# A change to a kernel

A Trainium2 kernel in raw Bass. Each change is traced through the code before it is run; then its result is given, and at the end why.

## The inputs

From the reference program:

~~~python
D_MODEL = 1024
BATCH = 1
SEQ = 512
DEPTH = 1
HEAD_DIM = 64
FOX_HEADS = 8
SB_HEADS = 4
POOL_GROUPS = 4
POOL_WINDOWS = (2, 4, 8, 16)
POOL_GROUP_DIM = 64
FOX_W = FOX_HEADS * HEAD_DIM
SB_W = SB_HEADS * HEAD_DIM
POOL_W = POOL_GROUPS * POOL_GROUP_DIM
D_MIX = FOX_W + POOL_W + SB_W
Q_BLOCK = 128
EPS = 1e-6
NEG = -1e30
IN_SPLITS = (
    FOX_W, FOX_W, FOX_W, FOX_W,
    FOX_HEADS,
    POOL_W, POOL_W,
    SB_W, SB_W, SB_W, SB_W,
)
D_IN = sum(IN_SPLITS)
PLE_DIM = 256
MIX_WIDTH = D_MODEL
ATTN_WIDTH = MIX_WIDTH // 2
CONV_WIDTH = MIX_WIDTH - ATTN_WIDTH
V_DIM = 64
NOPE_DIM = 64
ROPE_DIM = 32
N_ATTN_HEADS = ATTN_WIDTH // V_DIM
Q_RANK = D_MODEL // 4
KV_RANK = D_MODEL // 4
N_CONV_GROUPS = 8
CONV_K = 3
IN_COLS = Q_RANK + KV_RANK + ROPE_DIM + 3 * CONV_WIDTH
D_FF = ((8 * D_MODEL // 3 + 255) // 256) * 256
ROPE_THETA = 10000.0
_drawn_inputs = setup_inputs
def setup_inputs(seed=0):
    out = dict(first_inputs(seed))
    for name, value in second_inputs(seed + 1).items():
        if name != "x":
            out[name + "_2"] = value
    return out
def setup_inputs(seed=0):
    import zlib
    import numpy as np
    out = dict(_drawn_inputs(seed))
    spreads = {}
    factors = {'norm_g': 3.305,
     'q_norm_g': 31.107,
     'k_norm_g': 28.742,
     'pool_scale': 21.964,
     'ple_norm_2': 121.162,
     'mix_pre_norm_2': 8.0,
     'q_norm_2': 8.0,
     'kv_norm_2': 8.0,
     'attn_group_norm_2': 64.0,
     'conv_group_norm_2': 64.0,
     'mix_post_norm_2': 61.913,
     'ffn_pre_norm_2': 45.378,
     'ffn_post_norm_2': 63.124}
    for name, (base, spread) in spreads.items():
        noise = np.random.default_rng([zlib.crc32(name.encode()), seed]).standard_normal(out[name].shape)
        drawn = base * np.exp(spread * noise) if base else spread * noise
        out[name] = __import__('jax').numpy.asarray(drawn.astype(out[name].dtype))
    for name, factor in factors.items():
        out[name] = (out[name] * factor).astype(out[name].dtype)
    return out
~~~

## The kernel

This version passes the check below. Parts that the changes do not touch are left out, as marked.

~~~python
from contextlib import ExitStack
import numpy as np
import concourse.bass as bass
from concourse import mybir
P = 128
F32 = mybir.dt.float32
F32R = mybir.dt.float32r
BF16 = mybir.dt.bfloat16
I32 = mybir.dt.int32
ALU = mybir.AluOpType
ACT = mybir.ActivationFunctionType
AX_X = mybir.AxisListType.X
LOG_EXP = "natural_log_exp_and_others"
S, D = 512, 1024
T = S // P
KD = D // P
HD = 64
FOX_H, SB_H, MLA_H = 8, 4, 8
ROPE, HALF = 32, 16
QK2 = HD + ROPE
RANK = 256
SF_W = SB_H * HD + FOX_H
LQ_W = RANK + ROPE
# ... lines 24 to 30 left out
KERNEL = 3
# ... lines 32 to 39 left out
CH, NCH = {}, 0
for _name, _n in CHUNKS:
    CH[_name] = NCH
# ... lines 43 to 53 left out
def psum_tiles():
    tiles = {}
    for k in range(KD):
        tiles["h1", k] = (4 + k % 4, "dve", None)
    def group(name, banks, drainer, width_chunks, n=T):
        for t in range(n):
            chunk = CH[width_chunks[0]] + width_chunks[1] if t == n - 1 else None
            tiles[name, t] = (banks[t % len(banks)], drainer, chunk)
# ... lines 62 to 73 left out
            n += 1
    for name in ("sq", "sk"):
        for i in range(2):
            tiles[name, i] = (SIDE[i], "dve", CH[name] + i)
    for t in range(T):
# ... lines 79 to 96 stand in the diff
    tiles["krT", 0] = (0, "act", None)
    for t in range(T):
        for g in range(2):
            tiles["uq", t, g] = (2 * t + g, "act", CH["uq"] + 1 if (t, g) == (T - 1, 1) else None)
    for i in range(4):
        tiles["uk", i] = (i, "act", CH["uk"] if i == 3 else None)
    tiles["ssc", 0] = (7, "dve", None)
# ... lines 104 to 120 left out
                tiles["h3", 2 * t + n] = (4 + n, "dve", None)
    for n in range(4, 2 * T):
        tiles["h3", n] = (n, "dve", None)
# ... lines 124 to 139 left out
def tile_counts(tiles):
    full, drained, before, out = 0, {"act": 0, "dve": 0, "dve_last": 0}, {}, {}
    for key, (bank, drainer, chunk) in tiles.items():
        if chunk is None:
            full += 1
        drained[drainer] += 1
        own = (drainer, drained[drainer])
        out[key] = (bank, ("tile", full) if chunk is None else ("chunk", chunk + 1), before.get(bank), own)
        before[bank] = own
    return out
def hybrid_kernel(nc, x_d, w_d, cols_d, pos_d, wpool_d, pt_d, gains_d, out_d):
    tiles = tile_counts(psum_tiles())
    with ExitStack() as ctx:
        def sb(name, shape, dt=F32):
            return ctx.enter_context(nc.sbuf_tensor(name, shape, dt))
        def sem(name):
            return ctx.enter_context(nc.semaphore(name))
        x = sb("x", [P, T, D])
        h = sb("h", [P, 2, D])
        aT_hi = sb("aT_hi", [P, KD, S], F32R)
        aT_lo = sb("aT_lo", [P, KD, S], F32R)
        raw = sb("raw", [P, RAW, CW])
        w_hi = sb("w_hi", [P, SLOTS, CW], F32R)
        w_lo = sb("w_lo", [P, SLOTS, CW], F32R)
# ... lines 164 to 169 stand in the diff
        ident = sb("ident", [P, P])
        ident_b = sb("ident_b", [P, P], BF16)
        mask_le = sb("mask_le", [P, P], BF16)
        mask_lt = sb("mask_lt", [P, P], BF16)
        neg_tri = sb("neg_tri", [P, P])
        neg_one = sb("neg_one", [P, P])
        ones = sb("ones", [P, 1])
# ... lines 177 to 181 left out
        stat = sb("stat", [P, 4, 64])
# ... lines 183 to 185 left out
        bank = [ctx.enter_context(nc.psum_tensor(f"bank{i}", [P, 512], F32)) for i in range(8)]
# ... lines 187 to 227 left out
        y2 = [ar(5124 + t * D, D) for t in range(T - 1)] + [ar(18436, D)]
        act = ar(0, NF, S)
        sg_t = ar(11264, 2, S)
        emb = ar(12288, T, D)
        pe_raw = ar(2048, 2, S)
# ... lines 233 to 239 stand in the diff
        pt_in = sem("pt_in")
        rows_laid, c_rows_in = sem("rows_laid"), sem("c_rows_in")
        out_stored = sem("out_stored")
        masks_made, ident_made = sem("masks_made"), sem("ident_made")
        w_half, r_made, R_made = sem("w_half"), sem("r_made"), sem("R_made")
        gate_scaled, gate_made = sem("gate_scaled"), sem("gate_made")
        slot_free = sem("slot_free")
        hi_made, hi_shared, w_split, w_used = sem("hi_made"), sem("hi_shared"), sem("w_split"), sem("w_used")
        tile_full = sem("tile_full")
        drained = {"act": sem("drained_act"), "dve": sem("drained_dve"), "dve_last": sem("drained_dve_last")}
        sq_done = sem("sq_done")
        ms_made = sem("ms_made")
        rs_made = sem("rs_made")
        h_made, h_hi = sem("h_made"), sem("h_hi")
# ... lines 254 to 264 left out
        mix_hi, mix_lo = sem("mix_hi"), sem("mix_lo")
        x_new = sem("x_new")
        lat_scaled, roped, conv_c, conv_y, sq_y = (sem("lat_scaled"), sem("roped"), sem("conv_c"), sem("conv_y"),
                                                   sem("sq_y"))
        sqs_made = sem("sqs_made")
        group_rsqrt, y2_made = sem("group_rsqrt"), sem("y2_made")
# ... lines 271 to 274 left out
        def full(eng, key):
            kind, n = tiles[key][1]
            eng.wait_ge(tile_full if kind == "tile" else w_used, n)
        def tbank(key):
            return bank[tiles[key][0]]
# ... lines 280 to 309 left out
        def _(pool):
# ... lines 311 to 331 left out
            def split_halves(c, s):
                pool.wait_ge(raw_in[s], 16)
                for half in range(2):
                    at = slice(half * 512, (half + 1) * 512)
                    hi = nc.gpsimd.tensor_scalar(w_hi[:, s, at], raw[:, s, at], 1.0, 1.0, ALU.mult, ALU.mult)
                    hi.then_inc(hi_made if half else w_half, 1)
                    pool.wait_ge(hi_made if half else w_half, 1)
                    lo = nc.gpsimd.tensor_tensor(w_lo[:, s, at], raw[:, s, at], w_hi[:, s, at].bitcast(F32),
                                                 ALU.subtract)
                    lo.then_inc(w_split if half else w_half, 1)
            def split(c, s, shared, first=False, skipped=0):
# ... lines 343 to 353 left out
                for half in range(2):
                    at = slice(half * 512, (half + 1) * 512)
                    lo = nc.gpsimd.tensor_tensor(w_lo[:, s, at], raw[:, r, at], w_hi[:, s, at].bitcast(F32),
# ... lines 357 to 376 left out
        def _(pe):
            mm = nc.tensor.matmul
            def bank_free(key):
                before = tiles[key][2]
                if before is not None:
                    pe.wait_ge(drained[before[0]], before[1])
            def chunk(c):
                pe.wait_ge(w_split, c + 1)
                return w_hi[:, c % SLOTS, :], w_lo[:, c % SLOTS, :]
            def three(out, st_hi, st_lo, mv_hi, mv_lo, start, stop):
                mm(out, st_hi, mv_hi, start=start, stop=False)
                mm(out, st_hi, mv_lo, start=False, stop=False)
                return mm(out, st_lo, mv_hi, start=False, stop=stop)
            def left(k, t):
                return aT_hi[:, k, t * P:(t + 1) * P], aT_lo[:, k, t * P:(t + 1) * P]
            def weights_moving(keys, chunks, width, k0=0, rows=0, ready=None, late=None, before_last=None):
                def step(n, t, parts):
                    c, ks = chunks[n]
                    hi, lo = parts
                    if n == 0:
                        bank_free(keys[t])
                        if ready:
                            ready(t)
                    for kk, k in enumerate(ks):
                        at = slice(kk * width, (kk + 1) * width)
                        st = left(k0 + k, t)
                        end = n == len(chunks) - 1 and kk == len(ks) - 1
                        last = three(tbank(keys[t])[:, 0:width], st[0], st[1], hi[:, at], lo[:, at],
                                     start=(n == 0 and kk == 0), stop=end)
                    if t == T - 1:
                        last.then_inc(w_used, 1)
                    elif n == len(chunks) - 1:
                        last.then_inc(tile_full, 1)
                whole = len(chunks) - rows
                together = T - 1 if late else T
                for n in range(whole):
                    parts = chunk(chunks[n][0])
                    if late and n == whole - 1:
                        late()
                    for t in range(together):
                        step(n, t, parts)
                if late:
                    for n in range(whole):
                        step(n, T - 1, chunk(chunks[n][0]))
                for t in range(T if rows else 0):
                    if before_last and t == T - 1:
                        before_last()
                    for n in range(whole, len(chunks)):
                        step(n, t, chunk(chunks[n][0]))
            def weights_still(key, c):
                hi, lo = chunk(c)
# ... lines 428 to 432 left out
            def turn(out, in_):
                return nc.tensor.transpose(out, in_, ident[:, :])
            def turn_rows(name, src, ready, base, tiles_of=range(T)):
                for n in range(2 * tiles_of[0], 2 * tiles_of[-1] + 2):
                    t, half = n // 2, n % 2
                    if half == 0:
                        pe.wait_ge(ready, base + t + 1)
                    bank_free((name, n))
                    for b in range(4):
                        last = turn(tbank((name, n))[:, b * P:(b + 1) * P], src(t, 4 * half + b))
                    last.then_inc(tile_full, 1)
            def h_tile(t, k):
                return h[:, t % 2, k * P:(k + 1) * P]
            split_tiles = [0]
            def left_row():
                base = split_tiles[0]
                split_tiles[0] += 2 * T
                return lambda t: pe.wait_ge(mix_lo, base + 2 * (t + 1))
            def left_ready(n=2 * T):
                split_tiles[0] += n
                pe.wait_ge(mix_lo, split_tiles[0])
            pairs = [(0, (0, 1)), (1, (2, 3)), (2, (4, 5)), (3, (6, 7))]
# ... lines 455 to 463 left out
            def fq_step(t, k, last_of=None):
                at = slice(k % 2 * S, (k % 2 + 1) * S)
                st = left(k, t)
# ... lines 467 to 577 left out
            def sqk_piece(m):
                key = (("sq", 0), ("sq", 1), ("sk", 0), ("sk", 1))[m // KD]
                k = m % KD
                hi, lo = chunk(CH["sq"] + m // KD)
# ... lines 582 to 625 left out
            def out1_step(key, t, n, ks, start, end):
                hi, lo = chunk(CH["out1"] + n)
                if start:
                    bank_free((key, t))
                for kk, k in enumerate(ks):
                    st = left(k, t)
                    at = slice(kk * S, (kk + 1) * S)
                    last = three(tbank((key, t))[:, :], st[0], st[1], hi[:, at], lo[:, at], start=(start and kk == 0),
                                 stop=(end and kk == len(ks) - 1))
                if t == T - 1:
                    last.then_inc(w_used, 1)
                elif end:
                    last.then_inc(tile_full, 1)
# ... lines 639 to 658 left out
            sb_values(3)
            out1_beside(3)
            pe.wait_ge(a_made, SB_H * T)
            for n in range(2):
                for t in range(T):
# ... lines 664 to 681 stand in the diff
            pe.wait_ge(lat_scaled, 1)
            for i in range(4):
                bank_free(("latT", i))
                src = lat_q if i < 2 else lat_kv
                for t in range(T):
                    last = turn(tbank(("latT", i))[:, t * P:(t + 1) * P], src[:, t, (i % 2) * P:(i % 2 + 1) * P])
                last.then_inc(tile_full, 1)
# ... lines 689 to 692 left out
            last.then_inc(tile_full, 1)
            for k in range(2):
                left_ready(1)
                hi, lo = chunk(CH["uq"] + k)
                for t in range(T):
                    for g in range(2):
# ... lines 699 to 701 left out
                        st = left(k, t)
# ... lines 703 to 705 left out
                        if (t, g) == (T - 1, 1):
                            last.then_inc(w_used, 1)
                        elif k == 1:
                            last.then_inc(tile_full, 1)
            left_ready(2)
            hi, lo = chunk(CH["uk"])
            for i in range(4):
# ... lines 713 to 717 left out
                last.then_inc(w_used if i == 3 else tile_full, 1)
# ... lines 719 to 727 left out
            def out2c_piece(m):
                g, t, kk = m // 16, m // 4 % 4, m % 4
                key = ("out2c", g, t)
                hi, lo = chunk(CH["out2c"] + 2 * g + kk // 2)
                if kk == 0:
                    bank_free(key)
                st = left(4 + kk, t)
# ... lines 735 to 745 left out
            def out2a_block(t, g, k):
# ... lines 747 to 749 left out
                hi, lo = chunk(CH["out2a"] + 2 * g + k // 2)
                st = left(k, t)
                at = slice(k % 2 * 512, (k % 2 + 1) * 512)
                last = three(tbank(key)[:, :], st[0], st[1], hi[:, at], lo[:, at], start=(k == 0), stop=(k == 3))
                if t == T - 1 and k % 2:
                    last.then_inc(w_used, 1)
                elif k == 3:
                    last.then_inc(tile_full, 1)
# ... lines 758 to 763 left out
            for t in range(T):
# ... lines 765 to 767 left out
                if t == 0:
# ... lines 769 to 772 left out
                    last.then_inc(tile_full, 1)
            pe.wait_ge(p_split, 2)
            for t in range(T):
                for g in range(2):
                    hi, lo = chunk(CH["ple"] + g)
                    bank_free(("ple", g, t))
                    for k in range(2):
                        st = left(4 + k, t)
                        at = slice(k * S, (k + 1) * S)
                        last = three(tbank(("ple", g, t))[:, :], st[0], st[1], hi[:, at], lo[:, at], start=(k == 0),
# ... lines 783 to 789 stand in the diff
                for half in range(2):
                    cols_of = slice(half * 256, (half + 1) * 256)
                    for b in range(4):
                        hi, lo = chunk(CH["ffn"] + b)
# ... lines 794 to 800 stand in the diff
                                         aT_lo[:, k, cols_of], start=(k == 0), stop=(k == KD - 1))
                        if half:
                            last.then_inc(w_used, 1)
            def ffn_block(f, c):
                for b in range(4):
# ... lines 806 to 813 left out
                    last.then_inc(w_used, 1)
            def ffn_last(f, c):
                for b in range(2):
# ... lines 817 to 824 left out
                    last.then_inc(w_used, 1)
                pe.wait_ge(w_split, c + 4)
                pe.wait_ge(ffn_act, f)
                for k in range(KD):
                    for b in (2, 3):
# ... lines 830 to 833 left out
                        if k == KD - 1:
                            last.then_inc(w_used, 1)
# ... lines 836 to 884 left out
            def pgate_step(g, t, n, at=slice(0, S), key=None):
                key = key or ("pgate", g, t)
                hi, lo = chunk(CH["pgate"] + 4 * g + n)
# ... lines 888 to 891 left out
                for kk, k in enumerate(pairs[n][1]):
                    st = left(k, t)
# ... lines 894 to 907 left out
            for n in range(2, 4):
                for t in range(T):
# ... lines 910 to 912 left out
                    elif n == 3:
                        last.then_inc(tile_full, 1)
            for n in range(3):
                pgate_step(1, 0, n)
            pgate_step(1, 0, 3).then_inc(tile_full, 1)
            for t in range(1, T - 1):
                for n in range(4):
                    last = pgate_step(1, t, n)
                last.then_inc(tile_full, 1)
            for n in range(4):
                last = pgate_step(1, T - 1, n, slice(0, S // 2))
            last.then_inc(tile_full, 1)
            for n in range(4):
                pgate_step(1, T - 1, n, slice(S // 2, S), ("pgate", 2, T - 1)).then_inc(w_used, 1)
        @block.scalar
        def _(act_):
            A = nc.scalar.activation
            steps, rsq, order, sq = [0], [0], [0], [0]
            junk = PTf[:, 3072:4096]
            def own(ins):
                steps[0] += 1
                ins.then_inc(act_step, 1)
                act_.wait_ge(act_step, steps[0])
            def drain(key, ins):
                order[0] += 1
                assert tiles[key][3] == ("act", order[0]), key
                ins.then_inc(drained["act"], 1)
            def copy(out, in_, scale=1.0):
                return A(out, in_, ACT.Copy, scale=scale)
            def rsqrt(at):
                rsq[0] += 1
                act_.wait_ge(ms_made, rsq[0])
                own(A(stat[:, 2, at], stat[:, 1, at], ACT.Ln))
                A(stat[:, 2, at], stat[:, 2, at], ACT.Exp, scale=-0.5).then_inc(rs_made, 1)
            def squares(in_, at):
                if sq[0]:
                    act_.wait_ge(sq_done, sq[0])
                sq[0] += 1
# ... lines 951 to 966 stand in the diff
                    full(act_, (name, n))
                    split_hi(aT_hi[:, 4 * half:4 * half + 4, t * P:(t + 1) * P],
                             tbank((name, n))[:, :].rearrange("p (a b) -> p a b", b=P))
            act_.dma_start(g_col[:, :], gains_d[0, 0, :].rearrange("(k p) -> p k", p=P),
                            allow_slow_non_contiguous=True).then_inc(g_col_in, 16)
# ... lines 972 to 975 left out
            act_.wait_ge(g_col_in, 16)
# ... lines 977 to 987 left out
            def qk_rows(name, base):
                for t in range(T):
                    if base and t == 0:
                        act_.wait_ge(tile_full, tiles["qT", FOX_H // 2 - 1][1][1])
                    full(act_, (name, t))
                    copy(qk_raw[:, t, :], tbank((name, t))[:, :], stat[:, 3, t:t + 1]).then_inc(act_step, 1)
# ... lines 994 to 1001 left out
                    nc.scalar.sem_inc(drained["act"], 1)
            def heads_out(name, n, width, dst, scale=None):
                for i in range(n):
                    full(act_, (name, i))
                    drain((name, i), copy(dst[0:width, i, :], tbank((name, i))[0:width, :],
                                          1.0 if scale is None else scale))
            def pairs_out(name, dst, scale):
                for i in range(FOX_H // 2):
                    full(act_, (name, i))
                    copy(dst[0:HD, 2 * i, :], tbank((name, i))[0:HD, :], scale[0:HD])
                    drain((name, i), copy(dst[0:HD, 2 * i + 1, :], tbank((name, i))[HD:P, :], scale[HD:P]))
            act_.wait_ge(const_in, 48)
# ... lines 1014 to 1020 stand in the diff
                drain(("fv", t), copy(fv[:, t, :], tbank(("fv", t))[:, :], stat[:, 3, t:t + 1]))
            pairs_out("qT", q_aug, col("gq"))
            qk_rows("fk", T)
            rsqrt(slice(16, 48))
            for t in range(T):
                full(act_, ("sf", t))
                drain(("sf", t), copy(sf[:, t, :], tbank(("sf", t))[:, 0:SF_W], stat[:, 3, t:t + 1]))
# ... lines 1028 to 1047 left out
            def softmax_attention(base, heads, pair_out, beside):
                steps_ = heads * T
                for m in range(steps_ + 3):
                    if beside is not None:
                        beside(m)
                    if m < steps_:
# ... lines 1054 to 1058 left out
                        A(P_buf[:, n % 4, 0:kw], bank[n % 3][:, 0:kw], ACT.Exp, bias=negmax[:, n % 8:n % 8 + 1],
                          accum_out=esum[:, n % 8:n % 8 + 1]).then_inc(exped, 1)
# ... lines 1061 to 1074 left out
            act_.wait_ge(tile_full, tiles["y", 1][1][1])
# ... lines 1076 to 1094 left out
            act_.wait_ge(w_used, CH["sk"] + 2)
            mix_high(range(6))
            sb_logs(1)
            for i in range(SB_H):
                sb_weights(i)
                if i + 2 < SB_H:
# ... lines 1101 to 1119 stand in the diff
                full(act_, ("latT", i))
                split_hi(aT_hi[:, i, :], tbank(("latT", i))[:, :], col("gq2", i) if i < 2 else col("gkv2", i - 2))
            full(act_, ("krT", 0))
            own(copy(k2T[HD:QK2, 0, :], tbank(("krT", 0))[0:ROPE, :]))
            order[0] += 1
            assert tiles["krT", 0][3] == ("act", order[0])
            nc.scalar.sem_inc(drained["act"], 1)
            act_.wait_ge(w_used, CH["conv"] + 12)
            for j in range(4):
                split_hi(aT_hi[:, 4 + j, :], y[:, j, :], col("gc", j))
            for t in range(T):
                for g in range(2):
                    full(act_, ("uq", t, g))
                    drain(("uq", t, g), copy(q2[:, t, g * 384:(g + 1) * 384], tbank(("uq", t, g))[:, 0:384],
                                             QK2 ** -0.5))
            own(copy(k2T[HD:QK2, 1:, :], k2T[HD:QK2, 0:1, :].broadcast_to([ROPE, MLA_H - 1, S])))
            for i in range(4):
                full(act_, ("uk", i))
                own(copy(k2T[0:HD, 2 * i, :], tbank(("uk", i))[0:HD, :]))
                drain(("uk", i), copy(k2T[0:HD, 2 * i + 1, :], tbank(("uk", i))[HD:P, :]))
            rsqrt(slice(60, 64))
            for t in range(T):
                full(act_, ("uv", t))
                drain(("uv", t), copy(v2[:, t, :], tbank(("uv", t))[:, :]))
# ... lines 1144 to 1149 left out
            def out2c_out(m):
                if m % 4 == 0 and 0 < m <= 32:
                    g, t = (m // 4 - 1) // T, (m // 4 - 1) % T
                    if m == 4:
                        act_.wait_ge(group_rsqrt, 1)
# ... lines 1155 to 1164 stand in the diff
            act_.wait_ge(w_used, CH["out2c"] + 4)
            for k in range(2):
                copy(aT_hi[:, 4 + k, :], pe_raw[:, k, :]).then_inc(p_hi, 1)
            def weights_hi(c, s, used=None):
                act_.wait_ge(raw_in[s % RAW], (c - s % RAW) * (16 // RAW) + 16)
                if used is not None:
                    act_.wait_ge(w_used, used)
                copy(w_hi[:, s, :], raw[:, s % RAW, :]).then_inc(hi_shared, 1)
            def next_hi(c):
                weights_hi(c, c % SLOTS, used=c - 3)
            def ple_out(t):
                for g in range(2):
                    full(act_, ("ple", g, t))
                    drain(("ple", g, t), copy(emb[:, t, g * 512:(g + 1) * 512], tbank(("ple", g, t))[:, :]))
            def squares_x(t):
                act_.wait_ge(x_new, 3 * T + t + 1)
# ... lines 1181 to 1271 left out
        def _(dve):
            V = nc.vector
            steps, rsq, order, lows, sqn, hn, xn = [0], [0], [0], [0], [0], [0], [0]
            def own(ins):
                steps[0] += 1
                ins.then_inc(dve_step, 1)
                dve.wait_ge(dve_step, steps[0])
            def drain(key, ins):
                order[0] += 1
                assert tiles[key][3] == ("dve", order[0]), (key, order[0])
                ins.then_inc(drained["dve"], 1)
            def stt(out, in0, scalar, in1, op0, op1):
                return V.scalar_tensor_tensor(out=out, in0=in0, scalar=scalar, in1=in1, op0=op0, op1=op1)
            def rsqrt(at, width, ss=None):
                rsq[0] += 1
                V.tensor_scalar(stat[:, 1, at], stat[:, 0, at] if ss is None else ss, 1.0 / width, EPS, ALU.mult,
                                ALU.add).then_inc(ms_made, 1)
                dve.wait_ge(rs_made, rsq[0])
                if at.stop - at.start <= 2:
                    for c in range(at.start, at.stop):
                        y0, ms, r = (stat[:, j, c:c + 1] for j in (2, 1, 3))
                        own(V.tensor_scalar(r, y0, y0, ms, ALU.mult, ALU.mult))
                        own(V.tensor_scalar(r, r, -0.5, 1.5, ALU.mult, ALU.add))
                        own(V.tensor_scalar(r, r, y0, None, ALU.mult))
                    return
                own(V.tensor_tensor(stat[:, 3, at], stat[:, 2, at], stat[:, 2, at], ALU.mult))
                own(stt(stat[:, 3, at], stat[:, 3, at], -0.5, stat[:, 1, at], ALU.mult, ALU.mult))
                own(stt(stat[:, 3, at], stat[:, 3, at], 1.5, stat[:, 2, at], ALU.add, ALU.mult))
            def split_lo(key, out, in_, hi, scale=None):
                lows[0] += 1
                dve.wait_ge(mix_hi, lows[0])
                if scale is None:
                    ins = V.tensor_tensor(out, in_, hi, ALU.subtract)
                else:
                    ins = stt(out, in_, scale, hi, ALU.mult, ALU.subtract)
                ins.then_inc(mix_lo, 1)
                if key is not None:
                    order[0] += 1
# ... lines 1310 to 1323 stand in the diff
                    at = (slice(None), slice(4 * half, 4 * half + 4), slice(t * P, (t + 1) * P))
                    split_lo((name, n), aT_lo[at], tbank((name, n))[:, :].rearrange("p (a b) -> p a b", b=P),
                             aT_hi[at].bitcast(F32))
            dve.wait_ge(g_col_in, 16)
            for k in range(KD):
                split_lo(("h1", k), aT_lo[:, k, :], tbank(("h1", k))[:, :], aT_hi[:, k, :].bitcast(F32),
                         g_col[:, k:k + 1])
            sqn[0] += T
            dve.wait_ge(sq_done, sqn[0])
            rsqrt(slice(0, T), D)
            V.sem_inc(r_made, 1)
# ... lines 1335 to 1350 left out
            def scaled(key, out):
                full(dve, key)
                drain(key, V.tensor_tensor(out, tbank(key)[:, :], R[:, :], ALU.mult))
                dve.wait_ge(drained["dve"], order[0])
            def gate_rows(name, n, b0):
                for i in range(n):
                    scaled((name, i), gate[:, b0 + i, :])
                    V.sem_inc(gate_scaled, 1)
# ... lines 1359 to 1390 left out
            for i in range(2):
# ... lines 1392 to 1397 left out
                src, dst, reach = a, b, 0
                w = 1
                halves = (WINDOWS[2 * i], WINDOWS[2 * i + 1])
                while w < halves[1]:
# ... lines 1402 to 1408 left out
                    src, dst = dst, (c if dst is b else b)
# ... lines 1410 to 1476 left out
            def add_out1(key, half, t):
                full(dve, (key, t))
                at = x[:, t, half * 512:(half + 1) * 512]
                xn[0] += 1
                V.tensor_tensor(at, at, tbank((key, t))[:, :], ALU.add).then_inc(x_new, 1)
                dve.wait_ge(x_new, xn[0])
                order[0] += 1
                assert tiles[key, t][3] == ("dve", order[0]), key
                V.sem_inc(drained["dve"], 1)
            dve.wait_ge(pv_done, FOX_H)
            dve.wait_ge(drained["dve"], order[0])
            V.sem_inc(gated, 1)
# ... lines 1489 to 1499 left out
            sb_out(0)
            add_out1("out1a", 0, 2)
            sb_out(1)
            dve.wait_ge(sb_drained, SB_H // 2)
# ... lines 1504 to 1519 stand in the diff
                own(V.tensor_scalar(lat_q[:, t, 0:RANK], lat_q[:, t, 0:RANK], stat[:, 3, 48 + t:49 + t], None,
                                    ALU.mult))
                own(V.tensor_scalar(lat_kv[:, t, :], lat_kv[:, t, :], stat[:, 3, 52 + t:53 + t], None, ALU.mult))
            V.sem_inc(lat_scaled, 1)
# ... lines 1524 to 1526 left out
                own(V.tensor_tensor(w[2], t2, cn, ALU.mult))
                own(V.tensor_tensor(w[3], t1, sn, ALU.mult))
                own(V.tensor_tensor(t1, w[0], w[1], ALU.subtract))
                own(V.tensor_tensor(t2, w[2], w[3], ALU.add))
            dve.wait_ge(sines, 2)
# ... lines 1532 to 1542 stand in the diff
                own(V.tensor_scalar(y[:, j, :], uj[:, KERNEL - 1:], col("conv", j * KERNEL), None, ALU.mult))
                for tap in range(1, KERNEL):
                    own(stt(y[:, j, :], uj[:, KERNEL - 1 - tap:KERNEL - 1 - tap + S], col("conv", j * KERNEL + tap),
                            y[:, j, :], ALU.mult, ALU.add))
                full(dve, ("b", j))
                ins = V.tensor_tensor(y[:, j, :], y[:, j, :], tbank(("b", j))[:, :], ALU.mult)
                drain(("b", j), ins)
                dve.wait_ge(drained["dve"], order[0])
                V.sem_inc(conv_y, 1)
# ... lines 1552 to 1554 left out
            V.sem_inc(sqs_made, 1)
# ... lines 1556 to 1558 left out
            for j in range(4):
                split_lo(None, aT_lo[:, 4 + j, :], y[:, j, :], aT_hi[:, 4 + j, :].bitcast(F32), col("gc", j))
            dve.wait_ge(drained["act"], tiles["uq", T - 1, 1][3][1])
            for t in range(T):
                qt = q2[:, t, :].rearrange("p (h c) -> p h c", c=QK2)
                w = [rope_t[:, j, :].rearrange("p (a b) -> p a b", b=HALF) for j in range(4)]
# ... lines 1565 to 1578 stand in the diff
                split_lo(None, aT_lo[:, pair, :], out, aT_hi[:, pair, :].bitcast(F32), col("ga", pair))
                if pair > 0:
                    own(V.tensor_tensor(sqs[:, 0, :], sqs[:, 0, :], sq2[:, pair % 2, :], ALU.add))
                dve.wait_ge(mix_lo, lows[0])
                V.sem_inc(pv_drained, 1)
            softmax_attention(FOX_H * T, MLA_H, mla_pair)
            V.sem_inc(sqs_made, 1)
            def add_post(t, halves, at):
# ... lines 1587 to 1590 left out
                V.tensor_tensor(x[:, t, :], x[:, t, :], post_t[:, t % 2, :], ALU.add).then_inc(x_new, 1)
            def out2_row(t):
                for g in range(2):
# ... lines 1594 to 1599 left out
                    stt(at, tbank(key)[:, :], stat[:, 3, 56 + t:57 + t], at, ALU.mult, ALU.add).then_inc(y2_made, 1)
# ... lines 1601 to 1604 left out
                    V.sem_inc(drained[tiles[key][3][0]], 1)
                if t == 0:
                    order[0] += 1
                    V.sem_inc(drained["dve"], 1)
            def h3_row(t):
                if t >= 2:
                    full(dve, ("h3", 2 * (t - 2) + 1))
                at = 9 + 2 * (t + 1)
# ... lines 1613 to 1619 stand in the diff
                if t == 0:
                    for k in range(2):
                        dve.wait_ge(p_hi, k + 1)
                        V.tensor_tensor(aT_lo[:, 4 + k, :], pe_raw[:, k, :], aT_hi[:, 4 + k, :].bitcast(F32),
                                        ALU.subtract).then_inc(p_split, 1)
# ... lines 1625 to 1627 left out
                dve.wait_ge(sq_done, sqn[0])
# ... lines 1629 to 1638 left out
            dve.wait_ge(sq_done, sqn[0])
# ... lines 1640 to 1642 left out
            V.sem_inc(emb_made, 1)
            def ffn_rows(f, slot, c):
                dve.wait_ge(ffn_gate, f + 1)
                dve.wait_ge(w_used, c + 2)
                V.tensor_tensor(act[:, bass.ds(f, 1), :], sg_t[:, slot, :].unsqueeze(1),
                                bank[2 * slot + 1][:, :].unsqueeze(1), ALU.mult).then_inc(ffn_act, 1)
            for f in range(2):
                ffn_rows(f, f, CH["ffn"] + 2 * f)
            def stage(k, slot):
                dve.wait_ge(stage_hi, k + 1)
                V.tensor_tensor(aT_lo[:, slot, :].unsqueeze(1), act[:, bass.ds(k, 1), :],
                                aT_hi[:, slot, :].bitcast(F32).unsqueeze(1), ALU.subtract).then_inc(staged, 1)
# ... lines 1655 to 1690 left out
def cut_moving(w, ks, at=slice(None)):
# ... lines 1692 to 1695 left out
def lay_out_weights(w_in, w_out, w_in2, w_uq, w_ukv, w_out2, w_gate, w_up, w_down, w_ple, w_pgate):
    c = []
    pairs = [(0, 1), (2, 3), (4, 5), (6, 7)]
# ... lines 1699 to 1702 left out
        c.extend(cut_moving(w, ks, at) for ks in groups)
    def still(w, at, n):
        c.extend(cut_still(w, slice(at + i * P, at + (i + 1) * P)) for i in range(n))
    for at in (fq, fv, fk):
        moving(w_in, slice(at, at + S), pairs)
    moving(np.concatenate([w_in[:, sv:sv + SB_H * HD], w_in[:, ff:ff + FOX_H]], axis=1), slice(None), threes)
    for at, n in ((pg, 2), (px, 2), (fg, 4), (sg, 2), (sq, 2), (sk, 2)):
        still(w_in, at, n)
    for half in (pairs[:3], pairs[3:]):
# ... lines 1712 to 1717 left out
        for at in (cc, cx, cb):
# ... lines 1719 to 1723 left out
    for half in (pairs[2:], pairs[:2]):
# ... lines 1725 to 1731 left out
    moving(w_down, slice(None), [(k,) for k in range(NF)])
# ... lines 1733 to 1773 left out
~~~

## The check

Each version is built for the chip and then run in the instruction-level simulator with its race detector on. The run must end, and the outputs must be finite and agree with the reference within bounds. A version can fail by a data race, a semaphore race, a deadlock, NaN or inf, wrong values, a read of memory that it has not written, or a refusal by the build. The simulator fills memory that was never written with NaN and refuses most reads of bytes that still belong to an earlier tile.

## Change 1, to the kernel above

~~~diff
--- before.py
+++ after.py
@@ -79,18 +79,24 @@
         tiles["out1a", t] = (7, "dve", CH["out1"] + 2 if t == T - 1 else None)
     for t in range(T):
         if t == T - 1:
-            for half in range(2):
-                tiles["h2", half] = (4 * half, "dve", None)
+            for k in range(3):
+                tiles["h2", k] = (k, "dve", None)
         tiles["out1b", t] = (4 + t, "dve", CH["out1"] + 6 if t == T - 1 else None)
+        if t == T - 1:
+            for k in range(3, 6):
+                tiles["h2", k] = (k + 1, "dve", None)
         tiles["out1c", t] = (t, "dve", CH["out1"] + 7 if t == T - 1 else None)
-    for n in range(2, 2 * T):
-        tiles["h2", n] = (n // 2 + 4 * (n % 2), "dve", None)
+    for k, bank in ((6, 7), (7, 3)):
+        tiles["h2", k] = (bank, "dve", None)
+    for half in range(2):
+        tiles["h2_last", half] = (4 + half, "dve", None)
     group("lq", (0, 1, 2, 3), "act", ("lq", 2))
     group("lkv", (4, 5, 6, 7), "act", ("lkv", 1))
+    tiles["R2", 0] = (3, "dve", None)
     n = 0
     for j in range(4):
         for i, name in enumerate(("c", "xv", "b")):
-            tiles[name, j] = (n % 8, "act" if name == "c" else "dve", CH["conv"] + 3 * j + i)
+            tiles[name, j] = (n % 8, "dve", CH["conv"] + 3 * j + i)
             n += 1
     for i in range(4):
         tiles["latT", i] = (4 + i, "dve", None)
@@ -164,6 +170,7 @@
         g_pre = sb("g_pre", [P, D])
         g_post = sb("g_post", [P, D])
         g_col = sb("g_col", [P, KD])
+        g_col2 = sb("g_col2", [P, KD])
         R = sb("R", [P, S])
         PT = sb("PT", [P, 2, T, S])
         arena = sb("arena", [P, 19488])
@@ -233,7 +240,7 @@
         post_t = view(PTf, 1024, 2, D)
         gate_t = view(PTf, 3072, 2, S)
         x_in = [sem(f"x_in{j}") for j in range(KD // 2)]
-        g_col_in = sem("g_col_in")
+        g_col_in, g_col2_in = sem("g_col_in"), sem("g_col2_in")
         raw_in = [sem(f"raw_in{i}") for i in range(RAW)]
         const_in = sem("const_in")
         g_pre_in, g_post_in = sem("g_pre_in"), sem("g_post_in")
@@ -664,18 +671,62 @@
                     out1_step("out1c", t, 3 + n, pairs[n][1], n == 0, False)
             left_ready(2)
             pe.wait_ge(sb_drained, SB_H // 2)
-            for t in range(T):
+            def turn_rest(k):
+                pe.wait_ge(x_new, T + 2 * (T - 1) - (1 if k < KD // 2 else 0))
+                bank_free(("h2", k))
+                for t in range(T - 1):
+                    last = turn(tbank(("h2", k))[:, t * P:(t + 1) * P], x[:, t, k * P:(k + 1) * P])
+                last.then_inc(tile_full, 1)
+            for t in range(T):
+                out1_step("out1c", t, 5, pairs[2][1], False, False)
                 if t == T - 1:
-                    turn_rows("h2", h_tile, h_made, 0, range(0, 1))
-                out1_step("out1c", t, 5, pairs[2][1], False, False)
+                    for k in range(3):
+                        turn_rest(k)
                 out1_step("out1b", t, 6, pairs[3][1], True, True)
+                if t == T - 1:
+                    for k in range(3, 6):
+                        turn_rest(k)
                 out1_step("out1c", t, 7, pairs[3][1], False, True)
-            turn_rows("h2", h_tile, h_made, 0, range(1, T - 1))
-            weights_moving([("lq", t) for t in range(T)],
-                           [(CH["lq"], (0, 1, 2)), (CH["lq"] + 1, (3, 4, 5)), (CH["lq"] + 2, (6, 7))], LQ_W,
-                           ready=left_row(), late=lambda: turn_rows("h2", h_tile, h_made, 0, range(T - 1, T)))
+            def lq_step(n, t):
+                c, ks = ((CH["lq"], (0, 1, 2)), (CH["lq"] + 1, (3, 4, 5)), (CH["lq"] + 2, (6, 7)))[n]
+                hi, lo = chunk(c)
+                if n == 0:
+                    bank_free(("lq", t))
+                for kk, k in enumerate(ks):
+                    at = slice(kk * LQ_W, (kk + 1) * LQ_W)
+                    st = left(k, t)
+                    last = three(tbank(("lq", t))[:, 0:LQ_W], st[0], st[1], hi[:, at], lo[:, at], start=(k == 0),
+                                 stop=(k == KD - 1))
+                if t == T - 1:
+                    last.then_inc(w_used, 1)
+                elif n == 2:
+                    last.then_inc(tile_full, 1)
+            for n in range(3):
+                left_ready(2 if n == 2 else 3)
+                for t in range(T - 1):
+                    lq_step(n, t)
+                if n == 0:
+                    turn_rest(6)
+                    turn_rest(7)
+                    pe.wait_ge(x_new, 3 * T)
+                    for half in range(2):
+                        bank_free(("h2_last", half))
+                        for b in range(4):
+                            k = 4 * half + b
+                            last = turn(tbank(("h2_last", half))[:, b * P:(b + 1) * P],
+                                        x[:, T - 1, k * P:(k + 1) * P])
+                        last.then_inc(tile_full, 1)
+            left_ready(KD)
+            for n in range(3):
+                lq_step(n, T - 1)
             weights_moving([("lkv", t) for t in range(T)],
                            [(CH["lkv"], (0, 1, 2, 3)), (CH["lkv"] + 1, (4, 5, 6, 7))], RANK)
+            pe.wait_ge(r_made, 2)
+            bank_free(("R2", 0))
+            for t in range(T):
+                last = mm(tbank(("R2", 0))[:, t * P:(t + 1) * P], stat[:, 2, 4 + t:5 + t].broadcast_to([P, P]),
+                          ident[:, :], start=True, stop=True)
+            last.then_inc(tile_full, 1)
             for j in range(4):
                 for i, name in enumerate(("c", "xv", "b")):
                     weights_still((name, j), CH["conv"] + 3 * j + i)
@@ -783,7 +834,7 @@
                                      stop=(k == 1))
                     last.then_inc(w_used if t == T - 1 else tile_full, 1)
                 if t < 2:
-                    turn_rows("h3", h_tile, h_made, T, range(t, t + 1))
+                    turn_rows("h3", h_tile, h_made, 0, range(t, t + 1))
             h3_row = left_row()
             pe.wait_ge(drained["act"], tiles["ple", 1, T - 1][3][1])
             def ffn_first():
@@ -794,7 +845,7 @@
                         if b == 0:
                             h3_row(2 * half + 1)
                         if half == 0 and b >= 2:
-                            turn_rows("h3", h_tile, h_made, T, range(b, b + 1))
+                            turn_rows("h3", h_tile, h_made, 0, range(b, b + 1))
                         for k in range(KD):
                             at = slice(k * P, (k + 1) * P)
                             last = three(bank[b][:, cols_of], hi[:, at], lo[:, at], aT_hi[:, k, cols_of],
@@ -951,16 +1002,6 @@
                 A(junk[:, 0:in_.shape[-1]], in_, ACT.Square, accum_out=stat[:, 0, at:at + 1]).then_inc(sq_done, 1)
             def split_hi(out, in_, scale=1.0):
                 copy(out, in_, scale).then_inc(mix_hi, 1)
-            def norm_rows(name, ready, at0):
-                for t in range(T + 1):
-                    if t < T:
-                        ready(t)
-                        squares(x[:, t, :], at0 + t)
-                    if t > 0:
-                        rsqrt(slice(at0 + t - 1, at0 + t))
-                    if t > 1:
-                        turned_hi(name, range(t - 2, t - 1))
-                turned_hi(name, range(T - 1, T))
             def turned_hi(name, tiles_of=range(T)):
                 for n in range(2 * tiles_of[0], 2 * tiles_of[-1] + 2):
                     t, half = n // 2, n % 2
@@ -1014,7 +1055,8 @@
             act_.wait_ge(r_made, 1)
             qk_rows("fq", 0)
             act_.dma_start(g_post[:, :], gains_d[3, :, :]).then_inc(g_post_in, 16)
-            act_.dma_start(g_pre[:, :], gains_d[1, :, :]).then_inc(g_pre_in, 16)
+            act_.dma_start(g_col2[:, :], gains_d[1, 0, :].rearrange("(k p) -> p k", p=P),
+                            allow_slow_non_contiguous=True).then_inc(g_col2_in, 16)
             rsqrt(slice(16, 48))
             for t in range(T):
                 full(act_, ("fv", t))
@@ -1101,19 +1143,36 @@
                     sb_logs(i + 2)
             act_.wait_ge(gated, 2)
             mix_high(range(6, KD))
-            norm_rows("h2", lambda t: act_.wait_ge(x_new, T + 2 * (t + 1)), 4)
+            def rest_hi(k):
+                full(act_, ("h2", k))
+                split_hi(aT_hi[:, k, 0:3 * P], tbank(("h2", k))[:, 0:3 * P], g_col2[:, k:k + 1])
+            def squares_x2(t):
+                act_.wait_ge(x_new, T + 2 * (t + 1))
+                squares(x[:, t, :], 4 + t)
+            squares_x2(0)
+            squares_x2(1)
+            act_.wait_ge(g_col2_in, 16)
+            for k in range(6):
+                rest_hi(k)
+            squares_x2(2)
+            rest_hi(6)
+            rest_hi(7)
+            for k in range(KD):
+                if k % 4 == 0:
+                    full(act_, ("h2_last", k // 4))
+                split_hi(aT_hi[:, k, 3 * P:S], tbank(("h2_last", k // 4))[:, k % 4 * P:(k % 4 + 1) * P],
+                         g_col2[:, k:k + 1])
+            squares_x2(3)
+            rsqrt(slice(4, 8))
+            act_.wait_ge(r_made, 2)
             for name, dst, w, at0 in (("lq", lat_q, LQ_W, 48), ("lkv", lat_kv, RANK, 52)):
                 for t in range(T):
                     full(act_, (name, t))
-                    own(copy(dst[:, t, :], tbank((name, t))[:, 0:w]))
+                    own(copy(dst[:, t, :], tbank((name, t))[:, 0:w], stat[:, 3, 4 + t:5 + t]))
                     drain((name, t), A(PTf[:, 3072:3072 + RANK], tbank((name, t))[:, 0:RANK], ACT.Square,
-                                       accum_out=stat[:, 0, at0 + t:at0 + t + 1]))
+                                       scale=stat[:, 3, 4 + t:5 + t], accum_out=stat[:, 0, at0 + t:at0 + t + 1]))
             rsqrt(slice(48, 56))
             for j in range(4):
-                full(act_, ("c", j))
-                if j >= 2:
-                    act_.wait_ge(conv_y, j - 1)
-                drain(("c", j), copy(u[:, j % 2, KERNEL - 1:], tbank(("c", j))[:, :]))
                 act_.wait_ge(conv_y, j + 1)
                 A(sqs[:, 1, :] if j == 0 else sq2[:, j % 2, :], y[:, j, :], ACT.Square).then_inc(sq_y, 1)
             for i in range(4):
@@ -1155,10 +1214,9 @@
                     full(act_, ("out2c", g, t))
                     drain(("out2c", g, t), copy(y2[t][:, g * 512:(g + 1) * 512], tbank(("out2c", g, t))[:, :],
                                                 stat[:, 3, 60 + t:61 + t]))
-            act_.wait_ge(mix_lo, 4 * T + KD + 8)
+            act_.wait_ge(mix_lo, 6 * T + KD + 8)
             act_.dma_start(pe_raw, pt_d).then_inc(pt_in, 16)
             softmax_attention(FOX_H * T, MLA_H, pair_out, out2c_out)
-            act_.wait_ge(h_made, T)
             act_.dma_start(g_pre[:, :], gains_d[2, :, :]).then_inc(g_pre_in, 16)
             rsqrt(slice(56, 60))
             act_.wait_ge(pt_in, 16)
@@ -1310,14 +1368,6 @@
                     assert tiles[key][3] == ("dve", order[0]), key
                     dve.wait_ge(mix_lo, lows[0])
                     V.sem_inc(drained["dve"], 1)
-            def norm_row(name, at0, t):
-                sqn[0] += 1
-                dve.wait_ge(sq_done, sqn[0])
-                rsqrt(slice(at0 + t, at0 + t + 1), D)
-                if t >= 2:
-                    full(dve, (name, 2 * (t - 2) + 1))
-                stt(h[:, t % 2, :], x[:, t, :], stat[:, 3, at0 + t:at0 + t + 1], g_pre[:, :], ALU.mult,
-                    ALU.mult).then_inc(h_made, 1)
             def turned_lo(name, tiles_of=range(T)):
                 for n in range(2 * tiles_of[0], 2 * tiles_of[-1] + 2):
                     t, half = n // 2, n % 2
@@ -1504,16 +1554,29 @@
             V.sem_inc(gated, 1)
             mix_low(range(6, KD))
             add_out1("out1a", 0, 3)
-            dve.wait_ge(g_pre_in, 16)
-            for t in range(T + 1):
-                if t < T:
-                    add_out1("out1b", 0, t)
-                    add_out1("out1c", 1, t)
-                if t > 0:
-                    norm_row("h2", 4, t - 1)
-                if t > 1:
-                    turned_lo("h2", range(t - 2, t - 1))
-            turned_lo("h2", range(T - 1, T))
+            def rest_lo(k):
+                split_lo(("h2", k), aT_lo[:, k, 0:3 * P], tbank(("h2", k))[:, 0:3 * P],
+                         aT_hi[:, k, 0:3 * P].bitcast(F32), g_col2[:, k:k + 1])
+            for t in range(T - 1):
+                add_out1("out1b", 0, t)
+                add_out1("out1c", 1, t)
+            dve.wait_ge(g_col2_in, 16)
+            for k in range(3):
+                rest_lo(k)
+            add_out1("out1b", 0, T - 1)
+            for k in range(3, 6):
+                rest_lo(k)
+            add_out1("out1c", 1, T - 1)
+            rest_lo(6)
+            rest_lo(7)
+            for k in range(KD):
+                split_lo(("h2_last", k // 4) if k % 4 == 3 else None, aT_lo[:, k, 3 * P:S],
+                         tbank(("h2_last", k // 4))[:, k % 4 * P:(k % 4 + 1) * P],
+                         aT_hi[:, k, 3 * P:S].bitcast(F32), g_col2[:, k:k + 1])
+            sqn[0] += T
+            dve.wait_ge(sq_done, sqn[0])
+            rsqrt(slice(4, 8), D)
+            V.tensor_tensor(stat[:, 2, 4:8], stat[:, 3, 4:8], stat[:, 3, 4:8], ALU.mult).then_inc(r_made, 1)
             dve.wait_ge(drained["act"], tiles["lkv", T - 1][3][1])
             rsqrt(slice(48, 56), RANK)
             for t in range(T):
@@ -1532,11 +1595,16 @@
             w = [rope_t[:, j, 0:T * HALF].rearrange("p (a b) -> p a b", b=HALF) for j in range(4)]
             rotate(lat_q[:, :, RANK:RANK + HALF], lat_q[:, :, RANK + HALF:LQ_W], cs[:, 0, :, :], cs[:, 1, :, :], w)
             V.sem_inc(roped, 1)
+            full(dve, ("R2", 0))
+            drain(("R2", 0), V.tensor_copy(R[:, :], tbank(("R2", 0))[:, :]))
+            dve.wait_ge(drained["dve"], order[0])
             own(V.memset(u[:, :, 0:KERNEL - 1], 0.0))
             for j in range(4):
-                dve.wait_ge(drained["act"], tiles["c", j][3][1])
+                uj = u[:, j % 2, :]
+                full(dve, ("c", j))
+                drain(("c", j), V.tensor_tensor(uj[:, KERNEL - 1:], tbank(("c", j))[:, :], R[:, :], ALU.mult))
+                dve.wait_ge(drained["dve"], order[0])
                 full(dve, ("xv", j))
-                uj = u[:, j % 2, :]
                 ins = V.tensor_tensor(uj[:, KERNEL - 1:], uj[:, KERNEL - 1:], tbank(("xv", j))[:, :], ALU.mult)
                 drain(("xv", j), ins)
                 dve.wait_ge(drained["dve"], order[0])
@@ -1565,14 +1633,12 @@
                 sn, cn = (cs[:, j, t, :].unsqueeze(1).broadcast_to([P, MLA_H, HALF]) for j in (0, 1))
                 rotate(qt[:, :, HD:HD + HALF], qt[:, :, HD + HALF:], sn, cn, w)
             V.sem_inc(roped, 1)
-            def group_rms(key, at):
-                full(dve, (key, 0))
-                rsqrt(at, 512, ss=tbank((key, 0))[:, 0:T])
-                order[0] += 1
-                assert tiles[key, 0][3] == ("dve", order[0]), key
-                V.sem_inc(drained["dve"], 1)
-                V.sem_inc(group_rsqrt, 1)
-            group_rms("ssc", slice(60, 64))
+            full(dve, ("ssc", 0))
+            drain(("ssc", 0), V.tensor_tensor(stat[:, 0, 60:64], tbank(("ssc", 0))[:, 0:T], stat[:, 2, 4:8],
+                                              ALU.mult))
+            dve.wait_ge(drained["dve"], order[0])
+            rsqrt(slice(60, 64), 512)
+            V.tensor_tensor(stat[:, 3, 60:64], stat[:, 3, 60:64], stat[:, 3, 4:8], ALU.mult).then_inc(group_rsqrt, 1)
             def mla_pair(pair):
                 out = bank[6][:, :]
                 dve.wait_ge(sq_y, 4 + pair + 1)
@@ -1613,7 +1679,7 @@
                 stt(h[:, t % 2, :], x[:, t, :], stat[:, 3, at:at + 1], g_pre[:, :], ALU.mult, ALU.mult)\
                     .then_inc(h_made, 1)
             dve.wait_ge(g_post_in, 16)
-            dve.wait_ge(g_pre_in, 32)
+            dve.wait_ge(g_pre_in, 16)
             for t in range(T + 1):
                 if t < T:
                     out2_row(t)
~~~

### Trace

1. The hunks, in order:
- `psum_tiles`: `h2` 0..2 in banks 0,1,2; 3..5 in 4,5,6; 6,7 in 7,3. `h2_last` in 4,5; `R2` in 3; `c` is now drained by dve.
- New `g_col2` `[P, 8]` and semaphore `g_col2_in`.
- PE: `turn_rest`, `lq_step`, `h2_last` transposes, an `R2` matmul.
- `h3` base T becomes 0.
- ACT: `norm_rows` is removed; the row of gains goes to `g_col2`; `rest_hi`; lq/lkv are scaled by `stat[:, 3, 4+t]`; the `c` drain is gone; the `mix_lo` wait becomes `6 * T + KD + 8`; the `h_made` wait is gone.
- DVE: `norm_row` is removed; `rest_lo`, one `rsqrt(slice(4, 8))`, an `R` refill, `c` times `R`, a new `ssc` path, and `g_pre_in` 16.

2. Tile order. From `out1b,0` the table gives b0,c0,b1,c1,b2,c2, h2 0-2, b3, h2 3-5, c3, h2 6,7, last 0,1. DVE does three pairs of adds, `rest_lo` 0-2, b3, 3-5, c3, 6, 7, then last with its key at k=3 and k=7. The drain order and the asserts agree. PE raises `tile_full` for h2 0-2, 3-5, 6,7, last 0,1, then lq 0-2 at n=2; b3 and c3 go to `w_used`. This matches the table too.

3. Does PE transpose x too soon? `x_new` is 4 after out1a. The add of b2 makes 9 and c2 makes 10. `turn_rest` waits for 4+6-1 = 9 when k<4 (columns 0:512, written by b) and for 10 otherwise. `h2_last` waits for 12, which is c3. DVE meanwhile writes only `x[:, 3, :]`, while `turn_rest` reads rows 0..2. Ordered.

4. Are aT columns overwritten under out1? Tile h2,0 is full only after `out1_step("out1c", 3, 5, ...)`, the last use of k=4,5. The remaining b6 and c7 steps read k=6,7. `rest_hi(6)` needs a transpose issued after c7 at t=3. The Trainium skill's TensorE page says matmuls complete in program order, so the increment covers those reads. Columns 384:512 are written only after `h2_last`, and lq at t<3 reads 0:384.

5. Counts. `left_ready` takes 3, 3, 2 and then 8, so 16 increments against 8 before. `mix_lo` is h1 8 + mix 8 + h2 16 + latT 4 + y 4 = 40, and `6*4+8+8` = 40. ACT makes `mix_hi` in the same order k=0..7, then last 0..7, so each `lows` wait names the right hi.

6. Can a cycle form? PE at h2,3 needs banks 4,5,6, drained by the adds b0-b2. Bank 7 for h2,6 needs b3; bank 3 for h2,7 needs c3. c3 comes after `rest_lo` 3-5, whose hi parts need only PE steps before c7. `lq,3` waits for h2,7 and is issued last. `R2` waits for `r_made` 2, which needs `squares_x2(3)` and the ACT rsqrt, both ahead of the lq drains. Bank 3 is then freed by lq,3 on ACT, which needs only `r_made` 2. No cycle.

7. Rsqrt pairing: four calls are removed and one added on each side. Width 4 takes the vector path with `own` after each step. The write of `stat[:, 2, 4:8]` raises `r_made`; PE waits for 2, and DVE reads it again after `full(R2)`, which follows PE's wait. `stat[:, 3, 4:8]` reaches ACT through `r_made` 2. The squares complete through `sqn[0] += T`.

8. Values. aT holds x·g without r. lq and lkv get r on the copy and inside Square, so norm and EPS stay right. `R2` has stationary `stat[k,2]` broadcast and moving `ident`, so column n gets r² of token n. c·r²·xv is the true u before the convolution. b lacks one r, so y is the true y divided by r. ssc times r² gives the true sum of squares, and `stat[:, 3, 60:64]` times r restores the scale at `out2c`. The algebra closes.

9. Removed waits. ACT no longer writes `u`; DVE writes it with a wait for `drained["dve"]` between, and earlier reads were closed by `own`. `R` is refilled by DVE, whose `scaled` reads were waited for. `g_pre` now has its first load from row 2, with no earlier reader left, so 16 and the missing `h_made` wait fit. h3 starts `h_made` from 0, matching base 0. Another use in left-out lines cannot be excluded.

10. `group_rms` is removed. The attention side drains its tile inside `out2_row` (`if t == 0: order[0] += 1`); its rsqrt stands in left-out lines.

11. Operands: `c`·`R` and `ssc`·`stat` each have one PSUM input; the gains are `[P, 1]` scalars; the R2 matmul is fp32. `g_col2` adds 32 bytes per partition, and `g_col2_in` is awaited by both readers before use.

12. PSUM banks. For h2 0..7 each bank has one ACT read, then one DVE read behind `mix_hi`. `h2_last` has four slices per bank. DVE reads slice k=0 after `mix_hi`; does ACT wait before reading k=1 of bank 4? `split_hi` has no wait and `full` comes only at k%4 == 0. So the two engines may read one bank at once. The Trainium skill's PSUM page says such read pairs raise a collision on the chip. Both are reads, over data no one writes until `drained`: lkv,0 waits for h2_last,0, and DVE's last read follows ACT's last read through `mix_hi`. No memory conflict with a write exists. Whether the simulator's detector counts two reads is not shown.

13. Forecast: counts, banks, scales and waits close. The riskiest access is the pair of overlapping reads in banks 4 and 5. If it counts, it is a bank conflict; otherwise `dve.wait_ge(mix_hi, lows[0])` and the drain of `h2_last` order every write around it. A pass is the more likely result.

Verdict before the run: it passes the check (chance of passing: 64 in 100).

### Result

The version failed with a data race.

~~~text
PsumBankConflict: PSUM bank conflict (core 0): DVE READ(bank4) and the earlier Activation READ(bank4) both use PSUM bank 4, partitions 0-31, and nothing orders them: the earlier instruction is Activation instruction #213 and engine DVE is only synchronized with Activation instructions through #210.
Prior Instruction I-4913 : ACT Activation out=[dt.float32r@aT_hi_set+1920:[[4096, 128], [1, 128]]] in=[dt.float32@bank4_set+384:[[512, 128], [1, 128]], 0, dt.float32@g_col2_set+3:[[8, 128], [1, 1]], 0] func=ActivationFunctionType.Copy  update:S[mix_hi]++1
Current Instruction I-6270 : DVE TensorScalarPtr wait:S[mix_hi]>=25 out=[dt.float32r@aT_lo_set+384:[[4096, 128], [1, 128]]] in=[dt.float32@bank4_set:[[512, 128], [1, 128]], dt.float32@g_col2_set:[[8, 128], [1, 1]], dt.float32@aT_hi_set+384:[[4096, 128], [1, 128]]] op0=AluOpType.mult reverse0=False op1=AluOpType.subtract reverse1=False apply_transpose=False is_tensor_scalar_addr=False is_scalar_tensor_tensor=True is_tensor_tensor_scan=False negate_second_output=False  update:S[mix_lo]++1
~~~

## Trying a fix

Step 12 found it: `mix_hi` 25 is 8+8+8 plus slice k=0, while Activation #213 still reads k=3 of bank 4. The repair must hold DVE until all four slice reads of a bank are counted: 28, then 32. Other printed splits read a bank once per engine.

~~~diff
--- before.py
+++ after.py
@@ -1571,4 +1571,6 @@
             rest_lo(7)
             for k in range(KD):
+                if k % 4 == 0:
+                    dve.wait_ge(mix_hi, lows[0] + 4)
                 split_lo(("h2_last", k // 4) if k % 4 == 3 else None, aT_lo[:, k, 3 * P:S],
                          tbank(("h2_last", k // 4))[:, k % 4 * P:(k % 4 + 1) * P],
~~~

At k=0 `lows[0]` is 24, so DVE waits for 28; at k=4 it is 28 and the wait is for 32. Activation has then left the bank that DVE enters, and it needs nothing from DVE between its eight slice copies, so no cycle forms. No count changes. The remaining risk is a second fault that this one hid, in the new scaling, in `R2` or in an alias in left-out lines. A pass is more likely. Chance of passing: 76 in 100.

The patched version passed the check.

The run confirms that the waits for 28 and 32 remove the conflict in both banks and that no second fault that this check reports hid behind it; the patched version was not run on a chip. The patch cures the fault: it orders the reads themselves. It gives up only the overlap of DVE's first slice reads with ACT's later ones in the same bank. DVE can still read bank 4 while ACT reads bank 5.

## Why change 1 failed

The deciding rule comes from the message and the Trainium skill's PSUM page: two engines may not use one bank and quadrant unordered, even for two reads at disjoint columns. In the first kernel each `h2` tile had one ACT read per bank, so one `mix_hi` count covered the bank.

On a chip, reads that overlap in time could go wrong: that page measured ScalarE-read against VectorE-read collisions as an error with mostly wrong read data. This kernel was not run on one.

The trace in hindsight. Step 12 went wrong. It found the exact pair ("So the two engines may read one bank at once") and cited the collision rule, then closed on "No memory conflict with a write exists" and "Whether the simulator's detector counts two reads is not shown". It took the lack of a writer as grounds for a likely pass, although the page cited in that step counts reads against reads. The printed code was enough to see that the wait at k=0 leaves three ACT reads of bank 4 uncovered.

Step 13 repeated the error by naming `dve.wait_ge(mix_hi, lows[0])` as a closing line, although it covers one slice of four. Its ordering of writes was beside the point.

The `mix_lo` sum of 40 in step 5, the drain order in step 2 and the `x_new` values 9, 10 and 12 in step 3 recount correctly. Step 3's remark that DVE writes only `x[:, 3, :]` meanwhile is too strong: at `x_new` 9 the add of c2 may still write `x[:, 2, 512:1024]`, but the transposes released at 9 read columns below 512, so the order holds.

To carry over. When a change makes one engine read a PSUM bank in several slices and another engine reads the same bank and quadrant, check that every pair of their reads is ordered. Where the second engine follows the first, its wait must cover the first engine's last slice there, not just the matching one. Two reads of one bank and quadrant by different engines count as a conflict when nothing orders them, disjoint columns included.
